# A change to a kernel

A Trainium2 kernel in raw Bass. Each change is traced through the code before it is run; then its result is given, and at the end why.

## The inputs

From the reference program:

~~~python
D_MODEL = 1024
BATCH = 1
SEQ = 512
DEPTH = 1
N_META = 16
EPS = 1e-6
DA_HEADS = 4
DA_HEAD_DIM = 64
DA_V_DIM = 2 * DA_HEAD_DIM
DA_WIDTH = DA_HEADS * DA_V_DIM
ROPE_THETA = 500000.0
ROPE_DIM = DA_HEAD_DIM // 4
Q_BLOCK = 128
GLA_HEADS = 4
GLA_DK = 64
GLA_DV = 128
GLA_WIDTH = GLA_HEADS * GLA_DV
GLA_GATE_RANK = 16
GLA_TAU = 16.0
GLA_CHUNK = 64
MIX_WIDTH = DA_WIDTH + GLA_WIDTH
IN_SIZES = (DA_HEADS * 2 * DA_HEAD_DIM, DA_HEADS * 2 * DA_HEAD_DIM, DA_WIDTH, GLA_HEADS * GLA_DK, GLA_HEADS * GLA_DK, GLA_WIDTH, GLA_WIDTH, GLA_GATE_RANK, GLA_GATE_RANK)
IN_WIDTH = sum(IN_SIZES)
PEER_HEADS = 8
PEER_NKEYS = 128
PEER_EXPERTS = PEER_NKEYS * PEER_NKEYS
PEER_KEY_DIM = 128
PEER_TOPK = 16
PEER_BLOCK = 256
POOL_WINDOWS = (2, 4, 8, 16)
N_POOL_GROUPS = 4
D_POOL = D_MODEL // 2
POOL_GROUP = D_POOL // N_POOL_GROUPS
N_HEADS = 8
D_LAT = D_MODEL // 8
N_IDX_HEADS = 8
D_IDX = 32
INDEX_SCALE = (N_IDX_HEADS ** -0.5) * (D_IDX ** -0.5)
ATTN_SCALE = D_LAT ** -0.5
def setup_inputs(seed=0):
    out = dict(first_inputs(seed))
    for name, value in second_inputs(seed + 1).items():
        if name != "x":
            out[name + "_2"] = value
    return out
def setup_inputs(seed=0):
    import zlib
    import numpy as np
    out = dict(_drawn_inputs(seed))
    spreads = {}
    factors = {'gla_norm_w': 2.697, 'b_gate_2': 8.0, 'kv_norm_g_2': 3.579}
    for name, (base, spread) in spreads.items():
        noise = np.random.default_rng([zlib.crc32(name.encode()), seed]).standard_normal(out[name].shape)
        drawn = base * np.exp(spread * noise) if base else spread * noise
        out[name] = jnp.asarray(drawn.astype(out[name].dtype))
    for name, factor in factors.items():
        out[name] = (out[name] * factor).astype(out[name].dtype)
    return out
~~~

## The kernel

This version passes the check below. Parts that the changes do not touch are left out, as marked.

~~~python
import collections
import itertools
import math
from contextlib import ExitStack
import numpy as np
import concourse.bass as bass
from concourse import mybir
F32 = mybir.dt.float32
F32R = mybir.dt.float32r
BF16 = mybir.dt.bfloat16
U32 = mybir.dt.uint32
ALU = mybir.AluOpType
ACT = mybir.ActivationFunctionType
AX = mybir.AxisListType
P = 128
D = 1024
KD = D // P
T = 512
NT = T // P
META = 16
TM = META + T
HM = TM // 2
BANK = 512
NBANK = 8
SLAB = 2
SLOTS = 4
# ... lines 27 to 29 left out
DA_HEADS, DA_DIM, DA_V = 4, 64, 128
# ... lines 31 to 36 left out
CONSTS = {}
# ... lines 38 to 81 left out
        self.eng, self.sem, self.n = eng, sem, 0
        self.turn, self.per_turn = None, 0
# ... lines 84 to 89 left out
        self.turn, self.per_turn, self.start = turn, per_turn, self.n
# ... lines 91 to 93 left out
        self.turn = None
SEMAPHORES = []
class Scope:
# ... lines 97 to 100 left out
    def sem(self, name):
        sem = self.nc.alloc_semaphore(f"{self.name}_{name}")
        SEMAPHORES.append(sem)
        return sem
    def block(self):
        return self.ctx.enter_context(self.nc.Block())
class WeightRing:
    def __init__(self, s, side="left"):
        self.raw = s.sb("w_raw", [P, SLOTS, SLAB, BANK], side=side)
        self.hi = s.sb("w_hi", [P, SLOTS, SLAB, BANK], F32R, side=side)
        self.lo = s.sb("w_lo", [P, SLOTS, SLAB, BANK], F32R, side=side)
        self.next = 0
        self.landed = [s.sem(f"w_landed{k}") for k in range(SLOTS)]
# ... lines 114 to 117 left out
    def open_raw(self, pool):
        pool.sem_inc(self.raw_free, SLOTS)
    def open_slots(self, pe):
        pe.sem_inc(self.slot_free, SLOTS - 1)
    def load(self, sp, n, slot, src, parts=None):
        sp.wait_ge(self.raw_free, n + 1)
        width = src.shape[2]
        sp.dma_start(self.raw[:, slot, :src.shape[1], :width], src).then_inc(self.landed[slot], 16)
    def round_hi(self, act, n, slot, turn, width=BANK, rows=SLAB):
# ... lines 127 to 137 left out
def split_products(pe, out, lhs, rhs, start, stop, skip=False, frees=None):
    first = pe.matmul(out, lhs[0], rhs[0], start=start, stop=False, skip_group_check=skip)
    if frees is not None:
        first.then_inc(frees, 1)
# ... lines 142 to 145 left out
AHEAD, REST = slice(0, SLOTS - 1), slice(SLOTS - 1, None)
class Gemm:
    def __init__(self, s, ring, bank, name="", banks=NBANK):
        self.ring, self.bank, self.banks = ring, bank, banks
        self.tile_done, self.bank_free = s.sem(name + "tile_done"), s.sem(name + "bank_free")
        self.slab0, self.tile0 = ring.next, 0
    def plan(self, blocks, turns=1):
# ... lines 153 to 181 left out
    def on_sync(self, sp, b, turn=0, part=slice(None)):
# ... lines 183 to 185 left out
    def on_scalar(self, act, b, turn=0, part=slice(None)):
        for i in range(b["slabs"])[part]:
            n = b["slab0"] + i
            self.ring.round_hi(act, n + turn * b["per"][0], n % SLOTS,
                               n // SLOTS + turn * (b["per"][0] // SLOTS), b["width"])
    def on_gpsimd(self, pool, b, turn=0, part=slice(None)):
# ... lines 192 to 194 left out
    def on_tensor(self, pe, b, turn=0, between=None, ready=None):
        ring = self.ring
        for i in range(b["slabs"]):
            n = b["slab0"] + i
            pe.wait_ge(ring.lo_ready, n + 1 + turn * b["per"][0])
            for kk in range(SLAB):
                kt = i * SLAB + kk
                if ready:
                    ready(kt)
                first, final = kt == 0, kt == b["ktiles"] - 1
                for j, m in enumerate(b["ms"]):
                    n_tile = b["tile0"] + j
                    if first:
                        pe.wait_ge(self.bank_free, n_tile + 1 + turn * b["per"][1])
                    frees = ring.slot_free if kk == 0 and j == 0 else None
                    out = self.bank[:, n_tile % self.banks, :]
                    wh, wl = ring.hi[:, n % SLOTS, kk, :], ring.lo[:, n % SLOTS, kk, :]
                    if b["kind"] == "rows":
                        w = (wh[:, 0:b["width"]], wl[:, 0:b["width"]])
                        last = split_products(pe, out[:, 0:b["width"]], b["x"](kt, m), w, first, final, frees=frees)
                    else:
                        c = slice(m[0] * P, (m[0] + 1) * P)
                        x = b["x"](kt, m[1])
                        last = split_products(pe, out[:, 0:x[0].shape[-1]], (wh[:, c], wl[:, c]), x, first, final,
                                              frees=frees)
                    if final:
                        last.then_inc(self.tile_done, 1)
            if between:
                between(i)
    def take(self, eng, b, use, turn=0):
# ... lines 225 to 228 left out
class RowStats:
# ... lines 230 to 239 left out
    def on_scalar(self, act, ready):
        for j in range(self.tiles + 1):
            if j < self.tiles:
                t = self.order[j]
                ready(act, t)
                if j:
                    act.wait_ge(self.squared, j)
                src, n = self.tile(t)
                act.activation(self.junk[0:n, :], src, ACT.Square, accum_out=self.ss[0:n, t:t + 1])\
                    .then_inc(self.squared, 1)
            if j:
                t = self.order[j - 1]
                n = self.tile(t)[1]
                act.wait_ge(self.meaned, j)
                act.activation(self.root[0:n, t:t + 1], self.ss[0:n, t:t + 1], ACT.Sqrt).then_inc(self.rooted, 1)
# ... lines 255 to 268 left out
class NormColumns:
    def __init__(self, s, rows, meta, gain_col, hi, lo, ident, bank, xs=None, junk=None,
                 gain_landed=None, turn=0, meta_first=False):
        self.turn, self.meta_first = turn, meta_first
        self.gain_landed = gain_landed
        self.stats = RowStats(s, rows, meta, junk=junk)
        self.meta, self.gain, self.hi, self.lo, self.ident, self.bank = meta, gain_col, hi, lo, ident, bank
        self.xs = s.sb("n_xs", [P, self.stats.tiles, D]) if xs is None else xs
        self.mtmp = s.sb("n_mtmp", [P, KD, META]) if meta is not None else None
        self.scaled, self.turned = s.sem("n_scaled"), s.sem("n_turned")
        self.hi_done, self.done = s.sem("n_hi"), s.sem("n_done")
# ... lines 280 to 284 left out
    def on_scalar(self, act, ready, between=None, after_1=None):
        self.stats.on_scalar(act, ready)
        if between:
            between()
        if self.gain_landed is not None:
            act.wait_ge(self.gain_landed, 16)
        for k in range(KD):
            act.wait_ge(self.turned, k + 1)
            act.activation(self.hi[:, k, self.cols], self.bank[:, (k + self.turn) % NBANK, :], ACT.Copy,
                           scale=self.gain[:, k:k + 1]).then_inc(self.hi_done, 1)
            if k == 1 and after_1:
                after_1()
    def on_vector(self, dve, chain, between=None):
        def scale(t):
            src, n = self.stats.tile(t)
# ... lines 300 to 309 left out
        for k in range(KD):
            dve.wait_ge(self.hi_done, k + 1)
            dve.scalar_tensor_tensor(self.lo[:, k, self.cols], self.bank[:, (k + self.turn) % NBANK, :], self.gain[:, k:k + 1],
                                     self.hi[:, k, self.cols].bitcast(F32), ALU.mult, ALU.subtract)\
                .then_inc(self.done, 1)
        if self.meta is not None and not self.meta_first:
            dve.wait_ge(self.turned, KD + 1)
            self.take_meta(dve, chain, 0).then_inc(self.done, 1)
    def take_meta(self, dve, chain, b):
        src = self.bank[:, b, 0:KD * META].rearrange("p (k m) -> p k m", k=KD)
        gain = self.gain[:, :].unsqueeze(2).to_broadcast([P, KD, META])
        chain(dve.tensor_tensor(self.mtmp[:, :, :], src, gain, ALU.mult))
        hi = self.hi[:, :, 0:META]
# ... lines 323 to 326 left out
    def on_tensor(self, pe):
        def turn_token(t, k):
            last = pe.transpose(self.bank[:, (k + self.turn) % NBANK, t * P:(t + 1) * P],
                                self.xs[:, t, k * P:(k + 1) * P], self.ident)
            if t == NT - 1:
                last.then_inc(self.turned, 1)
        def turn_meta(b):
            for k in range(KD):
                last = pe.transpose(self.bank[:, b, k * META:(k + 1) * META],
                                    self.xs[0:META, NT, k * P:(k + 1) * P], self.ident[0:META, 0:META])
            return last
        if self.meta_first:
            pe.wait_ge(self.scaled, 1)
            turn_meta(NBANK - 1).then_inc(self.meta_turned, 1)
        for t in range(NT):
            pe.wait_ge(self.scaled, t + 1 + self.meta_first)
            for k in range(KD - self.meta_first):
                turn_token(t, k)
        if self.meta_first:
            pe.wait_ge(self.meta_done, 1)
            for t in range(NT):
                turn_token(t, KD - 1)
        elif self.meta is not None:
            pe.wait_ge(self.scaled, NT + 1)
            pe.wait_ge(self.done, 1)
            turn_meta(0).then_inc(self.turned, 1)
def phase_project_1(nc, bank, const, io, life):
    with ExitStack() as ctx:
        s = Scope(nc, ctx, "p1")
        FW, BW = 0, 1
        GK = GLA_HEADS * GLA_DK
# ... lines 358 to 361 left out
        gemm = Gemm(s, ring, bank, banks=5)
# ... lines 363 to 366 left out
        km, kmT = s.sb("km", [P, 2, META]), w2_bias[0:META, 0:GK]
# ... lines 368 to 374 left out
        S = {n: s.sem(n) for n in names}
        ident = const[:, CONSTS["ident"][0]:CONSTS["ident"][1]]
# ... lines 377 to 400 left out
        def columns(kt, half):
            c = slice(half * HM, (half + 1) * HM)
            return xh[:, kt, c], xl[:, kt, c]
# ... lines 404 to 442 left out
        def _(act):
# ... lines 444 to 452 left out
            norm.on_scalar(act, lambda e, t: e.wait_ge(x_landed[t], 16),
                           lambda: gemm.on_scalar(act, blocks[0], 0, AHEAD))
            round_to(gv_b["slab0"])
            for i, (n, ts) in enumerate(groups):
                act.wait_ge(S["y_done"], i + 1)
                act.activation(e[0:n, ts, :], e[0:n, ts, :], ACT.Exp, scale=-1.0).then_inc(S["e_done"], 1)
# ... lines 459 to 471 left out
            act.activation(km[:, :, :], bank[:, SIDE, 64:64 + 2 * META].rearrange("p (m c) -> p m c", m=2), ACT.Exp,
                           scale=-1.0).then_inc(S["grown"], 1)
# ... lines 474 to 478 left out
            for g in range(4):
                act.wait_ge(S["k_turned"], g + 1)
                act.activation(ksT[:, g, :, :].rearrange("p t c -> p (t c)"), bank[:, SIDE + 1 + g % 2, :], ACT.Copy)\
                    .then_inc(S["k_taken"], 1)
            act.wait_ge(S["k_turned"], 5)
            act.activation(kmT[:, :], bank[0:META, SIDE + 1, 0:GK], ACT.Copy).then_inc(S["k_taken"], 1)
            act.wait_ge(S["decayed"], 1)
            for i in range(4):
                round_to(v_b["slab0"] + i + 2)
                if i == 0:
                    act.wait_ge(S["kv_done"], 1)
                    for m in range(2):
                        last = act.activation(st[:, m, 0, :], bank[:, SIDE, m * GLA_DV:(m + 1) * GLA_DV], ACT.Copy,
                                              scale=decay_m[:, m:m + 1])
                    last.then_inc(S["kv_taken"], 1)
                for n in (2 * i, 2 * i + 1):
                    d, cp, half = chunk_units[n]
                    act.wait_ge(S["kv_done"], n + 2)
                    for j in range(2):
                        for m in range(2):
# ... lines 499 to 502 left out
                            last = act.activation(st[:, g, to, :],
                                                  bank[:, SIDE + (n + 1) % 3, (j * 2 + m) * GLA_DV:(j * 2 + m + 1) * GLA_DV],
                                                  ACT.Copy, scale=decay[:, g, ch:ch + 1])
                    last.then_inc(S["kv_taken"], 1)
            round_to(gr_b["slab0"] + SLOTS - 1)
        @block.tensor
        def _(pe):
            ring.open_slots(pe)
            pe.wait_ge(c_landed, 16)
            norm.on_tensor(pe)
            gemm.on_tensor(pe, zT_b, ready=lambda kt: pe.wait_ge(norm.done, max(kt + 1, 2)))
            gemm.on_tensor(pe, gq_b)
            pe.wait_ge(S["w2_landed"], 16 * 4)
            pe.wait_ge(gemm.bank_free, gemm.freed(zT_b))
            for t, n in tiles:
                if t >= 2:
                    pe.wait_ge(S["y_taken"], t - 1)
                cols = slice(META + t * P, META + (t + 1) * P) if t < NT else slice(0, META)
                pe.matmul(bank[0:n, SIDE + 1 + t % 2, :], L["zT"][rows96, 0, cols], w2[rows96, :], start=True, stop=True)\
                    .then_inc(S["z_done"], 1)
            gemm.on_tensor(pe, gk_b)
            gemm.on_tensor(pe, gv_b)
# ... lines 525 to 544 left out
            gemm.on_tensor(pe, q_b)
            pe.wait_ge(S["grown"], 5)
            for g in range(4):
# ... lines 548 to 550 left out
                for t in range(NT):
                    last = pe.transpose(bank[:, SIDE + 1 + g % 2, t * P:(t + 1) * P], ks[:, g, t * P:(t + 1) * P], ident)
                last.then_inc(S["k_turned"], 1)
            pe.wait_ge(S["km_done"], 1)
            pe.wait_ge(S["k_taken"], 4)
            for m in range(2):
                last = pe.transpose(bank[0:META, SIDE + 1, m * P:(m + 1) * P], km[:, m, :], ident)
            last.then_inc(S["k_turned"], 1)
            def within_chunks(t):
# ... lines 560 to 563 left out
                for d in range(2):
                    for hd in range(GLA_HEADS):
                        g, hp = 2 * d + hd // 2, hd % 2
                        r = slice(hp * GLA_DK, (hp + 1) * GLA_DK)
                        cols = slice((2 * d + hd // 2) * P, (2 * d + hd // 2 + 1) * P)
# ... lines 569 to 571 left out
            gemm.on_tensor(pe, k_b, between=within_chunks)
            def meta_state():
                pe.wait_ge(S["mid_taken"], 1)
                pe.wait_ge(gemm.bank_free, gemm.freed(gv_b))
# ... lines 576 to 581 left out
            def chunk_state(n):
# ... lines 583 to 587 left out
                for i in range(2):
                    t = 2 * half + i
                    r = slice(cp * CHUNK, (cp + 1) * CHUNK)
# ... lines 591 to 602 left out
            gemm.on_tensor(pe, v_b, between=states_after)
            def outputs(u):
# ... lines 605 to 611 left out
                for m in range(2):
                    hd = 2 * m + hp
                    r = slice(hp * GLA_DK, (hp + 1) * GLA_DK)
                    cols = slice(m * GLA_DV, (m + 1) * GLA_DV)
# ... lines 616 to 618 left out
                    for cp in range(2):
                        ch = 2 * t + cp
                        out = bank[cp * CHUNK:(cp + 1) * CHUNK, b, cols]
                        toks = slice(ch * CHUNK, (ch + 1) * CHUNK)
# ... lines 623 to 632 left out
            gemm.on_tensor(pe, gr_b, between=outputs_after)
        @block.vector
        def _(dve):
            chain = Chain(dve, vec)
            gemm.open_banks(dve)
            dve.memset(w2[96:P, :], 0.0).then_inc(S["zeroed"], 1)
            norm.on_vector(dve, chain)
            def take(b):
# ... lines 641 to 646 left out
                gemm.take(dve, b, use)
            def rotate(x, t0, t1, n):
# ... lines 649 to 656 left out
                dve.tensor_tensor(x1, r[0], r[1], ALU.subtract)
# ... lines 658 to 672 left out
            for i, (n, ts) in enumerate(groups):
                dve.wait_ge(S["ln_done"], i + 1)
                dve.scalar_tensor_tensor(y[0:n, ts, :], y[0:n, ts, :], 0.0, e[0:n, ts, :], ALU.min, ALU.subtract)\
# ... lines 676 to 678 left out
            dve.wait_ge(gemm.bank_free, gemm.freed(gk_b))
            for g in range(4):
                m = g % 2
                dve.wait_ge(S["grown"], g + 1)
                dve.scalar_tensor_tensor(qs[:, g, :], L["gqk"][:, m, META:TM], GLA_DK ** -0.5, qs[:, g, :],
                                         ALU.mult, ALU.mult)
                dve.tensor_tensor(ks[:, g, :], L["gqk"][:, 2 + m, META:TM], ks[:, g, :], ALU.mult)\
# ... lines 686 to 699 left out
            dve.tensor_tensor(km[:, :, :], km[:, :, :], L["gqk"][:, 2:4, 0:META], ALU.mult).then_inc(S["km_done"], 1)
            take(q_b)
            dve.wait_ge(gemm.bank_free, gemm.freed(q_b))
# ... lines 703 to 716 left out
            dve.wait_ge(gemm.bank_free, gemm.freed(k_b))
# ... lines 718 to 744 left out
def phase_diff_attention(nc, bank, const, io, life):
    with ExitStack() as ctx:
        s = Scope(nc, ctx, "da")
        q, k, km, v, vm, mix, mix_g, gr = (life[n] for n in ("q", "k", "k_m", "v", "v_m", "mix", "mix_g", "gr"))
        qT = s.sb("qT", [P, DA_HEADS, T])
        kT = s.sb("kT", [P, DA_HEADS, TM])
        norm_w, sq = s.sb("norm_w", [P, GLA_DV]), s.sb("sq", [P, NT * GLA_HEADS, GLA_DV])
        ss, root = s.sb("ss", [P, NT * GLA_HEADS]), s.sb("root", [P, NT * GLA_HEADS])
        p = s.sb("p", [P, 2, 2, TM])
        a = s.sb("a", [P, 2, TM])
        aT = s.sb("aT", [P, 2, T])
        aTm = s.sb("aTm", [META, 2, P])
        nmax, total, inv = s.sb("nmax", [P, 4]), s.sb("total", [P, 4]), s.sb("inv", [P, 4])
        lam_in = s.sb("lam_in", [P, 4, DA_DIM])
# ... lines 759 to 767 stand in the diff
        vec = s.sem("vector_steps")
        ident = const[:, CONSTS["ident"][0]:CONSTS["ident"][1]]
        turns = [(hd, t) for hd in range(DA_HEADS) for t in range(NT)]
        def pair(r, c):
            return 2 * c
        def scores_of(r, c):
            return bank[:, pair(r, c):pair(r, c) + 2, :].rearrange("p b n -> p (b n)")[:, 0:TM]
        O_BANK, M_BANK, W_BANK = 4, 5, 6
        block = s.block()
        @block.sync
        def _(sp):
            for n, name in enumerate(("da_lambda_q1", "da_lambda_k1", "da_lambda_q2", "da_lambda_k2")):
                sp.dma_start(lam_in[:, n, :], io[name].to_broadcast([P, DA_DIM])).then_inc(in_landed, 16)
# ... lines 781 to 786 stand in the diff
            act.activation(gr[:, :, :], gr[:, :, :], ACT.Silu).then_inc(gated, 1)
            act.wait_ge(mean, 1)
            act.activation(root[:, :], ss[:, :], ACT.Sqrt).then_inc(rooted, 1)
            act.wait_ge(lam_done, 1)
            act.activation(lam[:, :], lam_sum[:, :], ACT.Exp).then_inc(lam_exp, 1)
            for r in range(len(turns) + 3):
                if r >= 3:
# ... lines 794 to 797 left out
                    act.activation(aTm[:, e % 2, :], bank[0:META, M_BANK, 0:P], ACT.Copy)
                    act.activation(aT[:, e % 2, :], bank[:, W_BANK + e % 2, :], ACT.Copy).then_inc(aT_ready, 1)
                if r < len(turns):
                    for c in range(2):
                        u = 2 * r + c
                        act.wait_ge(maxed, u + 1)
                        if r >= 2:
                            act.wait_ge(diffed, r - 1)
                        act.activation(p[:, r % 2, c, :], scores_of(r, c), ACT.Exp,
                                       bias=nmax[:, u % 4:u % 4 + 1], accum_out=total[:, u % 4:u % 4 + 1])\
# ... lines 808 to 828 stand in the diff
                    for c in range(2):
                        u = 2 * r + c
                        if r:
                            pe.wait_ge(exped, u - 1)
                        cc = slice(c * DA_DIM, (c + 1) * DA_DIM)
                        b = pair(r, c)
                        pe.matmul(bank[:, b, :], qT[cc, hd, t * P:(t + 1) * P], kT[cc, hd, 0:BANK],
                                  start=True, stop=True)
                        pe.matmul(bank[:, b + 1, 0:TM - BANK], qT[cc, hd, t * P:(t + 1) * P],
                                  kT[cc, hd, BANK:TM], start=True, stop=True).then_inc(scored, 1)
                if 2 <= r <= len(turns) + 1:
# ... lines 840 to 842 left out
                    pe.transpose(bank[0:META, M_BANK, 0:P], a[:, e % 2, 0:META], ident)
                    for kt in range(NT):
                        last = pe.transpose(bank[:, W_BANK + e % 2, kt * P:(kt + 1) * P],
                                            a[:, e % 2, META + kt * P:META + (kt + 1) * P], ident)
# ... lines 847 to 853 left out
                    o = bank[:, O_BANK, 0:DA_V]
                    pe.matmul(o, aTm[:, e % 2, :], vm[:, hd * DA_V:(hd + 1) * DA_V], start=True, stop=False)
                    for kt in range(NT):
                        last = pe.matmul(o, aT[:, e % 2, kt * P:(kt + 1) * P],
                                         v[:, kt, hd * DA_V:(hd + 1) * DA_V], start=False, stop=kt == NT - 1)
                    last.then_inc(o_done, 1)
# ... lines 860 to 865 stand in the diff
            dve.wait_ge(in_landed, 16 * 4)
            for n in range(2):
                chain(dve.tensor_tensor(lam_prod[:, n, :], lam_in[:, 2 * n, :], lam_in[:, 2 * n + 1, :], ALU.mult))
            dve.tensor_reduce(lam_sum[:, :], lam_prod[:, :, :], AX.X, ALU.add).then_inc(lam_done, 1)
            dve.wait_ge(lam_exp, 1)
            chain(dve.tensor_tensor(lam[:, 0:1], lam[:, 1:2], lam[:, 0:1], ALU.subtract))
            chain(dve.tensor_scalar(lam[:, 0:1], lam[:, 0:1], -LAM_INIT, None, ALU.add))
            def weigh_linear(r):
                n, t = r, r // GLA_HEADS
                o = mix_g[:, t, r % GLA_HEADS * GLA_DV:(r % GLA_HEADS + 1) * GLA_DV]
                last = dve.scalar_tensor_tensor(o, o, root[:, n:n + 1], norm_w[:, :], ALU.mult, ALU.mult)
# ... lines 877 to 893 stand in the diff
            chain(dve.reciprocal(root[:, :], root[:, :]))
            def take_output(e):
                hd, t = turns[e]
                dve.wait_ge(o_done, e + 1)
                dve.tensor_copy(mix[:, t, hd * DA_V:(hd + 1) * DA_V], bank[:, O_BANK, 0:DA_V])\
# ... lines 899 to 924 left out
                    weigh_linear(r)
class TurnColumns:
    def __init__(self, s, source, hi, lo, ident, bank, name="t_"):
        self.source, self.hi, self.lo, self.ident, self.bank = source, hi, lo, ident, bank
        self.turned, self.hi_done, self.done = s.sem(name + "turned"), s.sem(name + "hi"), s.sem(name + "done")
    def on_tensor(self, pe, ks):
        for k in ks:
            for t in range(NT):
                last = pe.transpose(self.bank[:, k, t * P:(t + 1) * P], self.source(k, t), self.ident)
            last.then_inc(self.turned, 1)
    def on_scalar(self, act, ks):
        for k in ks:
            act.wait_ge(self.turned, k + 1)
            act.activation(self.hi[:, k, :], self.bank[:, k, :], ACT.Copy).then_inc(self.hi_done, 1)
    def on_vector(self, dve, ks):
        for k in ks:
            dve.wait_ge(self.hi_done, k + 1)
            dve.tensor_tensor(self.lo[:, k, :], self.bank[:, k, :], self.hi[:, k, :].bitcast(F32), ALU.subtract)\
                .then_inc(self.done, 1)
PEER_H, PEER_KEYS, PEER_K = 8, 128, 16
HP = 2 * PEER_H
def phase_mix_out(nc, bank, const, io, life):
    dead = list(SEMAPHORES)
    SEMAPHORES.clear()
    with ExitStack() as ctx:
        s = Scope(nc, ctx, "mo")
# ... lines 951 to 954 left out
        gemm = Gemm(s, ring, bank)
        x_landed = s.sem("x_landed")
        norm_w = s.sb("norm_w", [P, DA_V])
        sq = s.sb("sq", [P, NT * DA_HEADS, DA_V])
        ss, root = s.sb("ss", [P, NT * DA_HEADS]), s.sb("root", [P, NT * DA_HEADS])
        w_landed, squared, mean, rooted, weighed, vec = (
            s.sem("norm_w_landed"), s.sem("squared"), s.sem("mean"), s.sem("rooted"), s.sem("weighed"),
            s.sem("vector_steps"))
        ident = const[:, CONSTS["ident"][0]:CONSTS["ident"][1]]
        first, second = range(KD // 2), range(KD // 2, KD)
        HALF_K = KD // 2
        def source(k, t):
            rows, k = (mix_g, k) if k < HALF_K else (mix, k - HALF_K)
            return rows[:, t, k * P:(k + 1) * P]
        turn = TurnColumns(s, source, xh, xl, ident, bank)
        def part(c0):
            return dict(kind="rows", slab=lambda i, _: weight_slab(io["w_out"], (i + HALF_K // SLAB) % (KD // SLAB), c0),
                        width=BANK, ktiles=KD, x=lambda kt, m: (xh[:, kt, m * P:(m + 1) * P], xl[:, kt, m * P:(m + 1) * P]),
                        meta=False, c0=c0)
        blocks = gemm.plan([part(0), part(BANK)])
        block = s.block()
        @block.sync
        def _(sp):
            sp.dma_start(norm_w[:, :], io["da_subln_w"].to_broadcast([P, DA_V])).then_inc(w_landed, 16)
            for n, b in enumerate(blocks):
                gemm.on_sync(sp, b)
                if n == 0:
                    sp.dma_start(x_in[:, :, :], io["x"].rearrange("(t p) d -> p t d", p=P)).then_inc(x_landed, 16)
        @block.gpsimd
        def _(pool):
            ring.open_raw(pool)
            for b in blocks:
                gemm.on_gpsimd(pool, b)
# ... lines 988 to 1000 stand in the diff
        @block.tensor
# ... lines 1002 to 1014 stand in the diff
            chain = Chain(dve, vec)
            gemm.open_banks(dve)
            turn.on_vector(dve, first)
            dve.wait_ge(squared, 1)
            chain(dve.tensor_reduce(ss[:, :], sq[:, :, :], AX.X, ALU.add))
            dve.tensor_scalar(ss[:, :], ss[:, :], 1.0 / DA_V, EPS, ALU.mult, ALU.add).then_inc(mean, 1)
            dve.wait_ge(w_landed, 16)
# ... lines 1022 to 1024 left out
            for t in range(NT):
                for hd in range(DA_HEADS):
                    o = mix[:, t, hd * DA_V:(hd + 1) * DA_V]
                    n = t * DA_HEADS + hd
# ... lines 1029 to 1032 left out
            for b in blocks:
                gemm.take(dve, b, lambda j, m, got: dve.tensor_tensor(
                    h[:, m, b["c0"]:b["c0"] + BANK], got, x_in[:, m, b["c0"]:b["c0"] + BANK], ALU.add))
VALUE_BANKS = (0, 1, 2, 3, 6, 7)
RAW, RING = 4, 3
# ... lines 1038 to 1050 left out
def expert_stream():
    first = [("query", n) for n in range(8)] + [("up", n) for n in range(8)]
    second = [("query", n) for n in range(8, 12)] + [("up", n) for n in range(8, 16)]
    third = [("query", n) for n in range(12, HP)] + [("up", n) for n in range(16, PEER_KEYS)]
    return first + second + third + [("down", n) for n in range(PEER_KEYS)]
# ... lines 1056 to 1061 left out
def phase_peer(nc, bank, const, io, life):
    with ExitStack() as ctx:
# ... lines 1064 to 1077 left out
        ident = const[:, CONSTS["ident"][0]:CONSTS["ident"][1]]
# ... lines 1079 to 1090 left out
        with ExitStack() as first:
            f = Scope(nc, first, "pp")
            gain = f.sb("gain", [P, KD])
            keys = f.sb("keys", [P, HP, PEER_KEYS])
            qT = f.sb("qT", [P, 2, T])
# ... lines 1096 to 1106 left out
            norm = NormColumns(f, h, None, gain, xh, xl, ident, bank, gain_landed=gain_landed, turn=A_BANK)
# ... lines 1108 to 1114 left out
        names = ("keys_landed", "w_hi", "w_lo", "item_done", "taken", "scored", "score_taken", "vector_steps",
                 "sc_used", "shifted", "exped", "hot_done", "hot_used", "picked", "turned", "gpsimd_steps",
                 "hot_ready", "spread", "spread_taken", "gated", "h_hi", "h_lo", "rows_done",
                 "rows_added", "keys_ready", "blank", "zeroed", "scattered", "places_ready", "h_own_ready", "macs")
        S = {n: s.sem(n) for n in names}
# ... lines 1120 to 1123 left out
        w_landed = [s.sem(f"w_landed{k}") for k in range(RAW)]
# ... lines 1125 to 1138 left out
        def on_sync(sp):
            def load(i):
# ... lines 1141 to 1143 left out
                if kind == "query":
                    src = io["peer_w_q"].rearrange("(k p) n -> p k n", p=P)[:, :, n * P:(n + 1) * P]
                    dst = raw[:, i % RAW, :].rearrange("p (k j) -> p k j", k=KD)
                else:
                    src, dst = io["peer_u" if kind == "up" else "peer_v"][n, :, :], raw[:, i % RAW, :]
                sp.dma_start(dst, src).then_inc(w_landed[i % RAW], 16)
# ... lines 1150 to 1260 left out
        def on_scalar(act, ahead):
            def split_hi(i):
                act.wait_ge(w_landed[i % RAW], 16 * (i // RAW + 1))
                if i >= RING:
                    act.wait_ge(S["item_done"], i - RING + 1)
                act.activation(wh[:, i % RING, :], raw[:, i % RAW, :], ACT.Copy).then_inc(S["w_hi"], 1)
            def take_item(i):
                kind, n = stream[i]
                act.wait_ge(S["item_done"], i + 1)
                if kind == "query":
                    if n >= 2:
                        act.wait_ge(S["scored"], n - 1)
                    act.activation(qT[:, n % 2, :], bank[:, A_BANK + i % 2, :], ACT.Copy).then_inc(S["taken"], 1)
# ... lines 1274 to 1296 left out
            def split_hidden(n):
# ... lines 1298 to 1302 left out
                act.activation(hh[:, n % 4, :], a_in[:, n % 4, :], ACT.Copy).then_inc(S["h_hi"], 1)
# ... lines 1304 to 1320 left out
        def on_tensor(pe):
            def across(i):
# ... lines 1323 to 1326 left out
                for kt in range(KD):
                    c = slice(kt * P, (kt + 1) * P)
                    if i == 0:
                        pe.wait_ge(norm.done, kt + 1)
# ... lines 1331 to 1343 left out
            def turn_picks():
# ... lines 1345 to 1348 left out
                last.then_inc(S["turned"], 1)
# ... lines 1350 to 1382 left out
        def on_vector(dve, ahead, own, weigh):
            chain = Chain(dve, S["vector_steps"])
            made = itertools.count()
            def split_lo():
                i = next(made)
                dve.wait_ge(S["w_hi"], i + 1)
                dve.tensor_tensor(wl[:, i % RING, :], raw[:, i % RAW, :], wh[:, i % RING, :].bitcast(F32),
                                  ALU.subtract).then_inc(S["w_lo"], 1)
# ... lines 1391 to 1510 left out
            dve.wait_ge(S["turned"], 1)
# ... lines 1512 to 1543 left out
POOL_GROUPS, POOL_D = 4, 512
AH, LAT = 8, 128
IDX_H, IDX_D = 8, 32
# ... lines 1547 to 1571 left out
class SecondPlan:
    def __init__(self):
# ... lines 1574 to 1577 left out
        self.banks, self.before = {}, {}
        holder, turn = {}, 0
        for i, (kind, n) in enumerate(items):
            if kind in ROWS:
                half = n // (len([e for e in items if e[0] == kind]) // 2)
                first = 4 * (half if kind == "wo" else 1 - half)
# ... lines 1584 to 1607 left out
def phase_second(nc, bank, io, life):
    with ExitStack() as ctx:
# ... lines 1610 to 1613 left out
        def over(name, first, shape, dt=F32):
# ... lines 1615 to 1656 left out
        scale, conv_w = s.sb("scale", [P, POOL_GROUPS]), s.sb("conv_w", [P, 3, POOL_GROUPS])
# ... lines 1658 to 1673 left out
        S = {n: s.sem(n) for n in names}
        w_landed = [s.sem(f"w_landed{k}") for k in range(RAW)]
        taken_by = {"act": S["act_taken"], "dve": S["dve_taken"]}
        ident = const[:, CONSTS["ident"][0]:CONSTS["ident"][1]]
# ... lines 1678 to 1693 left out
        I_BANK, C_BANK, M_BANK = 4, 6, 7
# ... lines 1695 to 1713 left out
        def on_sync(sp):
            def tile_columns(w, c0, n):
                return w.rearrange("(k p) n -> p k n", p=P)[:, :, c0:c0 + n]
            def load(i):
# ... lines 1718 to 1721 left out
                if kind in ROWS:
                    w, per = (io["w_o"], 4) if kind == "wo" else (io["w_down"], KF // 2)
                    src = weight_slab(w, n % per, n // per * BANK)
                elif kind == "index":
                    src = tile_columns(io["w_index"], n * P, P)
                elif kind == "latent":
                    src = tile_columns(io["w_latent"], 0, LAT)
                elif kind == "weigh":
                    src = tile_columns(io["w_latent"], LAT, IDX_H)
                elif kind in PAIRS:
                    src = tile_columns(io["w_a" if kind == "ya" else "w_c"], 2 * n * P, 2 * P)
                elif kind == "yb":
                    src = tile_columns(io["w_b"], n * P, P)
                elif kind in ("silu", "up"):
                    src = tile_columns(io["w_gate_up"], n // 2 * BANK + (kind == "up") * 2 * P + n % 2 * P, P)
                else:
                    first = {"u": 0, "q": 512, "cb": 1960, "cc": 1960 + 512, "cu": 1960 + 1024, "gate": 3496}[kind]
                    src = tile_columns(w2, first + n * P, P)
                k = src.shape[1]
                sp.dma_start(raw[:, i % RAW, 0:width(i)].rearrange("p (k n) -> p k n", k=k), src)\
                    .then_inc(w_landed[i % RAW], 16)
# ... lines 1743 to 1768 left out
        def on_gpsimd(pool):
# ... lines 1770 to 1779 left out
            for g in range(POOL_GROUPS):
                src, lo = u[:, g, :], 0
                for j in range(g + 1):
# ... lines 1783 to 1785 left out
                    src = dst
# ... lines 1787 to 1802 left out
        def split_hi(act, i):
            act.wait_ge(w_landed[i % RAW], 16 * (i // RAW + 1))
# ... lines 1805 to 1811 left out
        def on_scalar(act):
            def take(i):
# ... lines 1814 to 1826 left out
                elif kind == "weigh":
                    act.activation(wiT[:, :], got[0:IDX_H, :], ACT.Copy).then_inc(S["act_taken"], 1)
                else:
# ... lines 1830 to 1834 left out
                    if len(banks) == 2:
                        act.activation(dst[:, 0:HM], got[:, 0:HM], ACT.Copy)
                        act.activation(dst[:, HM:TM], bank[:, banks[1], 0:HM], ACT.Copy).then_inc(S["act_taken"], 1)
                    else:
                        act.activation(dst, got, ACT.Copy).then_inc(S["act_taken"], 1)
            def relu(n):
# ... lines 1841 to 1844 left out
                first = I_BANK + 2 * (hd % 2)
                pair = bank[:, first:first + 2, :].rearrange("p b n -> p (b n)")
                act.activation(rel[:, n % 2, 0:seen(t)], pair[:, 0:seen(t)], ACT.Relu).then_inc(S["relued"], 1)
            def attend(n):
# ... lines 1849 to 1854 left out
                if 3 <= n <= NP + 2:
                    e = n - 3
                    t = pairs[e][0]
                    act.wait_ge(S["turned"], e + 1)
# ... lines 1859 to 1863 left out
                if n < NP:
                    t = pairs[n][0]
                    act.wait_ge(S["maxed"], n + 1)
                    if n >= 3:
                        act.wait_ge(S["turned"], n - 2)
# ... lines 1869 to 1902 left out
            for k in range(KD):
                act.wait_ge(S["x_turned"], k + 1)
                act.activation(xh[:, k, tokens], bank[:, k, :], ACT.Copy, scale=gain[:, k:k + 1]).then_inc(S["x_hi"], 1)
            act.wait_ge(S["small_landed"], 16 * 5)
            for i in range(N):
# ... lines 1908 to 1916 left out
                if i == at["q", 1]:
                    c_stats.on_scalar(act, lambda e, t: e.wait_ge(S["c_rows"], 1))
                if i == at["q", 4]:
                    act.wait_ge(S["c_back"], 1)
                    act.activation(cT[:, META:TM], bank[:, C_BANK, :], ACT.Copy)
                    act.activation(cT[:, 0:META], bank[:, M_BANK, 0:META], ACT.Copy).then_inc(S["c_ready"], 1)
# ... lines 1923 to 1928 left out
                if i == at["yb", 0]:
                    act.wait_ge(S["conv_done"], 1)
                    act.wait_ge(S["o_lo"], NP)
                    act.activation(vh[:, :, :], conv, ACT.Copy).then_inc(S["conv_hi"], 1)
                if kind == "yc":
                    for d in (2 * n, 2 * n + 1):
                        act.wait_ge(S["summed_c"], d + 1)
                        act.activation(mh[:, d, :], m_sum[:, d, :], ACT.Copy).then_inc(S["m_hi"], 1)
                if (kind, n) == ("wo", 7):
                    norm_2.on_scalar(act, lambda e, t: e.wait_ge(S["h_done"], t + 1))
                if kind == "up":
                    act.wait_ge(S["hidden"], n + 1)
                    act.activation(ah[:, n, :], hid[:, n % 2, :], ACT.Copy).then_inc(S["a_hi"], 1)
            last_stats.on_scalar(act, lambda e, t: e.wait_ge(S["h_done"], NT + t + 1))
        def on_tensor(pe):
            def across(i, after):
# ... lines 1945 to 1949 left out
                xs_h, xs_l, first = columns_of(kind)
# ... lines 1951 to 1969 left out
                else:
# ... lines 1971 to 1976 left out
                    for kt in range(KD):
# ... lines 1978 to 1982 left out
                        if (kind, n) == ("silu", 0):
                            pe.wait_ge(norm_2.done, kt + 1)
# ... lines 1985 to 2008 left out
            def attend(n):
# ... lines 2010 to 2026 left out
                if 2 <= n <= NP + 1:
# ... lines 2028 to 2036 left out
                    last.then_inc(S["turned"], 1)
# ... lines 2038 to 2057 left out
            for i in range(N):
# ... lines 2059 to 2087 left out
                if i == at["q", 3]:
# ... lines 2089 to 2091 left out
                    pe.transpose(bank[:, M_BANK, 0:META], cm[:, :], ident[0:META, 0:META]).then_inc(S["c_back"], 1)
# ... lines 2093 to 2100 left out
        def lower(dve, i):
            dve.wait_ge(S["w_hi"], i + 1)
            dve.tensor_tensor(wl[:, i % RING, 0:width(i)], raw[:, i % RAW, 0:width(i)],
                              wh[:, i % RING, 0:width(i)].bitcast(F32), ALU.subtract).then_inc(S["w_lo"], 1)
# ... lines 2105 to 2116 left out
        def on_vector(dve):
# ... lines 2118 to 2160 left out
            def attend(n):
                if n >= 4:
# ... lines 2163 to 2166 left out
                    dve.tensor_tensor(ol[:, hd, cols], bank[:, O_BANK, 0:P], oh[:, hd, cols].bitcast(F32),
                                      ALU.subtract).then_inc(S["o_lo"], 1)
# ... lines 2169 to 2251 left out
            for k in range(KD):
                dve.wait_ge(S["x_hi"], k + 1)
                dve.scalar_tensor_tensor(xl[:, k, tokens], bank[:, k, :], gain[:, k:k + 1],
                                         xh[:, k, tokens].bitcast(F32), ALU.mult, ALU.subtract).then_inc(S["x_done"], 1)
# ... lines 2256 to 2258 left out
            for i in range(N):
# ... lines 2260 to 2262 left out
                if i == 1:
                    dve.wait_ge(S["x_turned"], KD + 1)
                    src = bank[:, I_BANK, 0:KD * META].rearrange("p (k m) -> p k m", k=KD)
# ... lines 2266 to 2330 left out
        bank = whole.enter_context(nc.psum_tensor("bank", [P, NBANK, BANK], F32))
# ... lines 2332 to 2419 left out
def kernel(**inputs):
# ... lines 2421 to 2424 left out
    for name, a in layouts({n: np.asarray(a) for n, a in inputs.items()}).items():
        a = np.ascontiguousarray(a)
        arrays[f"in_{name}"] = a
        io[name] = nc.dram_tensor(f"in_{name}", a.shape, mybir.dt.from_np(a.dtype), kind="ExternalInput").ap()
    for name, shape in SCRATCH.items():
        io[name] = nc.dram_tensor(f"scratch_{name}", shape, F32, kind="Internal").ap()
    io["out"] = nc.dram_tensor("out", (T, D), F32, kind="ExternalOutput").ap()
# ... lines 2432 to 2434 left out
~~~

## The check

Each version is built for the chip and then run in the instruction-level simulator with its race detector on. The run must end, and the outputs must be finite and agree with the reference within bounds. A version can fail by a data race, a semaphore race, a deadlock, NaN or inf, wrong values, a read of memory that it has not written, or a refusal by the build. The simulator fills memory that was never written with NaN and refuses most reads of bytes that still belong to an earlier tile.

## Change 1, to the kernel above

~~~diff
--- before.py
+++ after.py
@@ -759,9 +759,10 @@
         lam_prod = s.sb("lam_prod", [P, 2, DA_DIM])
         lam_sum, lam = s.sb("lam_sum", [P, 2]), s.sb("lam", [P, 2])
         in_landed = s.sem("in_landed")
-        cols_ready, w_landed = s.sem("cols_ready"), s.sem("norm_w_landed")
+        q_ready, k_ready, w_landed = s.sem("q_ready"), s.sem("k_ready"), s.sem("norm_w_landed")
         squared, mean, rooted, gated = s.sem("squared"), s.sem("mean"), s.sem("rooted"), s.sem("gated")
-        tp, lam_exp, lam_done = s.sem("transposed"), s.sem("lam_exp"), s.sem("lam_done")
+        q_turned, k_turned = s.sem("q_turned"), s.sem("k_turned")
+        lam_exp, lam_done = s.sem("lam_exp"), s.sem("lam_done")
         scored, maxed, exped, pair_done = s.sem("scored"), s.sem("maxed"), s.sem("exped"), s.sem("pair_done")
         diffed, a_turned, aT_ready = s.sem("diffed"), s.sem("a_turned"), s.sem("aT_ready")
         o_done, o_taken = s.sem("o_done"), s.sem("o_taken")
@@ -781,6 +782,9 @@
             sp.dma_start(norm_w[:, :], io["gla_norm_w"].to_broadcast([P, GLA_DV])).then_inc(w_landed, 16)
         @block.scalar
         def _(act):
+            for hd in range(DA_HEADS):
+                act.wait_ge(q_turned, hd + 1)
+                act.activation(qT[:, hd, :], bank[:, hd, :], ACT.Copy, scale=DA_DIM ** -0.5).then_inc(q_ready, 1)
             act.activation(sq[:, :, :].rearrange("p (t h) v -> p t h v", t=NT),
                            mix_g[:, :, :].rearrange("p t (h v) -> p t h v", h=GLA_HEADS), ACT.Square)\
                 .then_inc(squared, 1)
@@ -808,21 +812,20 @@
                             .then_inc(exped, 1)
         @block.tensor
         def _(pe):
-            def columns(n, src):
-                if n >= 4:
-                    pe.wait_ge(cols_ready, n - 3)
+            def columns(b, hd, src, turned):
                 for t in range(NT):
-                    last = pe.transpose(bank[:, n % 4, t * P:(t + 1) * P], src(t), ident)
-                last.then_inc(tp, 1)
+                    last = pe.transpose(bank[:, b, t * P:(t + 1) * P], src[:, t, hd * P:(hd + 1) * P], ident)
+                last.then_inc(turned, 1)
             for hd in range(DA_HEADS):
-                columns(hd, lambda t: q[:, t, hd * P:(hd + 1) * P])
+                columns(hd, hd, q, q_turned)
+                columns(DA_HEADS + hd, hd, k, k_turned)
+            pe.wait_ge(q_ready, 1)
             for hd in range(DA_HEADS):
-                columns(DA_HEADS + hd, lambda t: k[:, t, hd * P:(hd + 1) * P])
-            for hd in range(DA_HEADS):
-                last = pe.transpose(bank[:, 4, hd * META:(hd + 1) * META], km[:, hd * P:(hd + 1) * P],
+                last = pe.transpose(bank[:, 0, hd * META:(hd + 1) * META], km[:, hd * P:(hd + 1) * P],
                                     ident[0:META, 0:META])
-            last.then_inc(tp, 1)
-            pe.wait_ge(cols_ready, 2 * DA_HEADS + 1)
+            last.then_inc(k_turned, 1)
+            pe.wait_ge(q_ready, DA_HEADS)
+            pe.wait_ge(k_ready, DA_HEADS + 1)
             for r in range(len(turns) + 3):
                 if r < len(turns):
                     hd, t = turns[r]
@@ -860,6 +863,13 @@
         @block.vector
         def _(dve):
             chain = Chain(dve, vec)
+            for hd in range(DA_HEADS):
+                dve.wait_ge(k_turned, hd + 1)
+                dve.tensor_copy(kT[:, hd, META:TM], bank[:, DA_HEADS + hd, :]).then_inc(k_ready, 1)
+            dve.wait_ge(k_turned, DA_HEADS + 1)
+            dve.tensor_copy(kT[:, :, 0:META],
+                            bank[:, 0, 0:DA_HEADS * META].rearrange("p (h m) -> p h m", m=META))\
+                .then_inc(k_ready, 1)
             dve.wait_ge(squared, 1)
             chain(dve.tensor_reduce(ss[:, :], sq[:, :, :], AX.X, ALU.add))
             dve.tensor_scalar(ss[:, :], ss[:, :], 1.0 / GLA_DV, EPS, ALU.mult, ALU.add).then_inc(mean, 1)
@@ -877,17 +887,6 @@
                 if r % GLA_HEADS == GLA_HEADS - 1:
                     chain(last)
                     dve.tensor_tensor(mix_g[:, t, :], mix_g[:, t, :], gr[:, t, :], ALU.mult)
-            for hd in range(DA_HEADS):
-                dve.wait_ge(tp, hd + 1)
-                dve.tensor_scalar(qT[:, hd, :], bank[:, hd % 4, :], DA_DIM ** -0.5, None, ALU.mult)\
-                    .then_inc(cols_ready, 1)
-            for hd in range(DA_HEADS):
-                dve.wait_ge(tp, DA_HEADS + hd + 1)
-                dve.tensor_copy(kT[:, hd, META:TM], bank[:, hd % 4, :]).then_inc(cols_ready, 1)
-            dve.wait_ge(tp, 2 * DA_HEADS + 1)
-            dve.tensor_copy(kT[:, :, 0:META],
-                            bank[:, 4, 0:DA_HEADS * META].rearrange("p (h m) -> p h m", m=META))\
-                .then_inc(cols_ready, 1)
             dve.wait_ge(w_landed, 16)
             dve.wait_ge(rooted, 1)
             dve.wait_ge(gated, 1)
@@ -988,13 +987,14 @@
             nc.clear_and_free_semaphores(dead)
         @block.scalar
         def _(act):
+            turn.on_scalar(act, first)
             act.activation(sq[:, :, :].rearrange("p (t h) v -> p t h v", t=NT),
                            mix[:, :, :].rearrange("p t (h v) -> p t h v", h=DA_HEADS), ACT.Square)\
                 .then_inc(squared, 1)
-            turn.on_scalar(act, first)
+            gemm.on_scalar(act, blocks[0], 0, slice(0, 1))
             act.wait_ge(mean, 1)
             act.activation(root[:, :], ss[:, :], ACT.Sqrt).then_inc(rooted, 1)
-            gemm.on_scalar(act, blocks[0], 0, AHEAD)
+            gemm.on_scalar(act, blocks[0], 0, slice(1, SLOTS - 1))
             turn.on_scalar(act, second)
             gemm.on_scalar(act, blocks[0], 0, REST)
             gemm.on_scalar(act, blocks[1])
@@ -1002,13 +1002,15 @@
         def _(pe):
             ring.open_slots(pe)
             turn.on_tensor(pe, first)
-            pe.wait_ge(turn.done, HALF_K)
+            def turned(kt):
+                if kt < HALF_K:
+                    pe.wait_ge(turn.done, kt + 1)
             def turn_rest(i):
                 if i == 1:
                     pe.wait_ge(weighed, 1)
                     turn.on_tensor(pe, second)
                     pe.wait_ge(turn.done, KD)
-            gemm.on_tensor(pe, blocks[0], between=turn_rest)
+            gemm.on_tensor(pe, blocks[0], between=turn_rest, ready=turned)
             gemm.on_tensor(pe, blocks[1])
         @block.vector
         def _(dve):
~~~

### Trace

1. The hunks in order, no judgement.
 - Hunk 1: in `phase_diff_attention`, `cols_ready` and `tp` go; `q_ready`, `k_ready`, `q_turned`, `k_turned` come.
 - Hunk 2: ScalarE now writes `qT[:, hd, :]` from banks 0..3 with scale `DA_DIM ** -0.5`, before the Square.
 - Hunk 3: TensorE turns q into banks 0..3, k into banks 4..7, and the meta keys into bank 0, columns 0..63.
 - Hunk 4: VectorE copies k from banks 4..7 and meta from bank 0 at its start.
 - Hunk 5: VectorE's old copies go.
 - Hunk 6: in `phase_mix_out`, ScalarE does `turn.on_scalar(act, first)` first, then Square, weight slab 0, the wait on `mean`, the root, slabs 1..2.
 - Hunk 7: TensorE's `pe.wait_ge(turn.done, HALF_K)` becomes `wait_ge(turn.done, kt + 1)` per k-tile through `ready=turned`.

2. Names and counts, hunk 1. Two more semaphores are allocated in total. The printed users of `tp` and `cols_ready` are all replaced. The total cannot be formed from the printed lines, but growth is two.

3. q path. For hd=0 TensorE writes bank 0 and `last.then_inc(turned, 1)` makes `q_turned` 1. ScalarE waits for 1, reads bank 0, raises `q_ready` to 1. At hd=2, bank 2 and value 3; at hd=3, bank 3 and value 4. Is a bank reused before its reader is done? Before the r loop each q bank is written once, except bank 0, and that reuse is behind `pe.wait_ge(q_ready, 1)`. ScalarE may read PSUM, and the output is fp32 in SBUF, so the operands are legal. The scale multiplies in fp32 as the VectorE form did.

4. k path. TensorE writes banks 4, 5, 6, 7 and `k_turned` reaches 1..4. The meta transposes write four pieces of 16 columns in bank 0 and raise it to 5. VectorE waits 1..4, then 5, and copies to `kT[:, hd, META:TM]` and `kT[:, :, 0:META]`, which are disjoint. `bank[:, 0, 0:DA_HEADS * META]` is 64 columns, all written. Could a VectorE read of bank 0 meet a score matmul? `scores_of` starts at bank 0, but TensorE first does `pe.wait_ge(k_ready, DA_HEADS + 1)`, and the fifth increment is on that very copy.

5. Could banks 4..7 be hit early by `O_BANK`, `M_BANK` or `W_BANK` = 4, 5, 6? Their users come inside the r loop, after both waits. At r=0, c=0 uses banks 0 and 1, c=1 uses banks 2 and 3; all four q reads are done because `q_ready` is 4.

6. Does the new order form a cycle? TensorE's transposes wait on `q_ready` 1 only. ScalarE's first waits need only TensorE. VectorE needs `k_turned` 5, which needs `q_ready` 1, then `squared`, which ScalarE issues after its four q copies. ScalarE then waits on `mean`, which VectorE supplies. No cycle. The first attention part closes on its own lines.

7. Hunk 6, ScalarE of `phase_mix_out`. `first` is k=0..3. `TurnColumns.on_tensor` writes `self.bank[:, k, ...]`, so banks 0..3. ScalarE waits `turned` k+1 and writes `xh`. VectorE waits `hi_done` k+1 and reads the same bank: `dve.tensor_tensor(self.lo[:, k, :], self.bank[:, k, :], ...)`, raising `turn.done`. Source for k<4 is `mix_g`, so the later Square of `mix` loses nothing. VectorE writes `mix` only after waiting on `squared` and `rooted`-side work; Square still precedes it. `slice(0, 1)` and `slice(1, SLOTS - 1)` give slabs 0, then 1 and 2, which together are `AHEAD`. `REST` gives slab 3. The weight order is unchanged.

8. Does moving slab 0 deadlock? It needs the loaded slab and nothing from VectorE in the printed lines; the body of `round_hi` is left out. VectorE's `mean` needs `squared`, already issued. No cycle shows.

9. Hunk 7. Operands of the product first: at kt=0, `turned(0)` waits `turn.done` 1, so `xh[:, 0]` and `xl[:, 0]` exist. At kt=1..3 it waits 2..4. At kt=4 there is no wait in `turned`, but `turn_rest(1)` has run after slab 1 (kt=2, 3) and waits for `KD`. Reads of `xh` and `xl` are therefore covered.

10. The old single wait also covered something else: banks. Which banks do the tiles of `blocks[0]` take? `out = self.bank[:, n_tile % self.banks, :]`, with `self.tile0` 0 and `banks=NBANK`. The block is `rows` kind, `meta=False`, with x slices `m * P:(m + 1) * P` over 512 tokens, so four tiles. The planning body is left out, but `turn_rest` turns k=4..7 into banks 4..7 while this block accumulates, so its four open tiles can only be in banks 0..3. These are the banks from which `first` is read.

11. Trip kt=0 by hand. `turn.done` is at least 1: only bank 0's VectorE read is known finished. j=0 writes bank 0, safe. j=1 waits `bank_free` 2 and writes bank 1 with `start=True`. j=2 writes bank 2, j=3 bank 3. Nothing in `ready(kt)` runs between these, as it stands before the loop over `ms`.

12. Does `bank_free` supply the missing order? `gemm.open_banks(dve)` stands before `turn.on_vector(dve, first)`, so the opening credit is given before any of the four lo subtractions. It says nothing about VectorE's reads of banks 1..3.

13. Does `ring.lo_ready` supply it? TensorE waits for lo_ready 1, which follows slab 0's hi rounding on ScalarE. That now stands after `turn.on_scalar(act, first)`, so the four ScalarE reads come earlier in a FIFO queue. But it stands before `act.wait_ge(mean, 1)`. In the old order the hi work followed `mean`, which VectorE raised after its four subtractions. Now neither route passes through VectorE. Lo rounding is reached through `gemm.on_gpsimd(pool, b)`, and no printed GpSimd wait names `turn.done`.

14. So VectorE's read of bank 3 (waiting only for `hi_done` 4) and TensorE's matmul into bank 3 at kt=0 have no order. The same holds for banks 1 and 2. Were the matmul first, the transposed `mix_g` would be overwritten and `xl` would be wrong. The Trainium skill's PSUM page states that a TensorE write and a VectorE read in one bank and quadrant at once raise `PSUM_COLLISION` and must be semaphore-guarded by bank. The Square and slab-0 rounding make the subtraction likely to finish first in time, so values may come out right; elapsed time is not an order, and a race detector looks at the missing edge.

15. The remaining places. The second turn into banks 4..7 still waits on `weighed`, and VectorE has by then passed its first reads. `blocks[1]` reaches banks 4..7 only after `turn.done` is 8.

16. Weighing: the attention half closes. The mix-out half lost a bank guard on both of its old routes, the full `HALF_K` wait and the `mean` wait before slab 0. No cycle, unwritten read or illegal operand was found. The forecast is a data race between VectorE's lo subtractions of banks 1..3 and TensorE's first matmuls of `blocks[0]`. The remaining doubt is an unseen wait inside the ring's omitted lines.

Verdict before the run: it fails with a data race (chance of passing: 8 in 100).

### Result

The version failed with a data race.

~~~text
PsumBankConflict: PSUM bank conflict (core 0): PE WRITE(bank) and the earlier DVE READ(bank) both use PSUM bank 1, partitions 0-31, and nothing orders them: the earlier instruction is DVE instruction #299 and engine PE is only synchronized with DVE instructions through #298.
Prior Instruction I-3165 : DVE TensorTensor wait:S[mo_t_hi]>=2 out=[dt.float32r@mo_xl_set+512:[[4096, 128], [1, 512]]] in=[dt.float32@bank_set+512:[[4096, 128], [1, 512]], dt.float32@mo_xh_set+512:[[4096, 128], [1, 512]]] op=AluOpType.subtract  update:S[mo_t_done]++1
Current Instruction I-2936 :  PE Matmult wait:S[mo_bank_free]>=2 out=[dt.float32@bank_set+512:[[4096, 128], [1, 512]]] in=[dt.float32r@mo_w_hi_set:[[4096, 128], [1, 512]], dt.float32r@mo_xh_set+128:[[4096, 128], [1, 128]]] start_tensor_calc=True stop_tensor_calc=False tile_size=(128, 128) tile_position=(0, 0) 
~~~

## Trying a fix

Steps 10 to 14 found it. PE's I-2936, waiting only for `mo_bank_free` 2, is tile j=1; DVE's I-3165, #299, is the k=1 subtraction raising `mo_t_done`. Turning both halves in banks 4..7 separates them and keeps the per-k-tile waits.

~~~diff
--- before.py
+++ after.py
@@ -930,14 +930,14 @@
         for k in ks:
             for t in range(NT):
-                last = pe.transpose(self.bank[:, k, t * P:(t + 1) * P], self.source(k, t), self.ident)
+                last = pe.transpose(self.bank[:, 4 + k % 4, t * P:(t + 1) * P], self.source(k, t), self.ident)
             last.then_inc(self.turned, 1)
     def on_scalar(self, act, ks):
         for k in ks:
             act.wait_ge(self.turned, k + 1)
-            act.activation(self.hi[:, k, :], self.bank[:, k, :], ACT.Copy).then_inc(self.hi_done, 1)
+            act.activation(self.hi[:, k, :], self.bank[:, 4 + k % 4, :], ACT.Copy).then_inc(self.hi_done, 1)
     def on_vector(self, dve, ks):
         for k in ks:
             dve.wait_ge(self.hi_done, k + 1)
-            dve.tensor_tensor(self.lo[:, k, :], self.bank[:, k, :], self.hi[:, k, :].bitcast(F32), ALU.subtract)\
+            dve.tensor_tensor(self.lo[:, k, :], self.bank[:, 4 + k % 4, :], self.hi[:, k, :].bitcast(F32), ALU.subtract)\
                 .then_inc(self.done, 1)
 PEER_H, PEER_KEYS, PEER_K = 8, 128, 16
~~~

`blocks[0]` then accumulates in banks 0..3, which no transpose of this phase touches. The new risk is reuse of banks 4..7 by the second half, but `turned(3)` has waited for `turn.done` 4 before `turn_rest(1)`, and each subtraction follows ScalarE's read. `blocks[1]` starts after `turn.done` 8. No semaphore or buffer is added. The remaining doubt is a user of `TurnColumns` in left-out lines, or a second fault behind the first. Chance of passing: 85 in 100.

The patched version passed the check.

The pass confirms separate banks for `blocks[0]` and the first turn; the patched version was not run on a chip. It cures the fault without a new wait and keeps every hunk, giving up separate banks for the two turned halves. On I-2936 itself the message prints only the wait for `mo_bank_free` 2; PE had passed `turn.done` 1 and `lo_ready` 1 before it. No hunk was tested alone.

## Why change 1 failed

The Trainium skill's PSUM page decides: TensorE writes and VectorE reads must be guarded with semaphores by bank and quadrant, since the chip does not arbitrate. Before the change, `pe.wait_ge(turn.done, HALF_K)` covered all four reads. So did the wait for `lo_ready` 1, because slab 0 was then rounded after `mean`; the change removed both orders. An overlap would raise an error and could spoil the read, and a matmul landing first would corrupt `xl`.

The trace in hindsight. The forecast was right. Step 11 decided it, and steps 12 and 13 removed the other possible orders.

Step 10, and the fix after it, took banks 0 to 3 for `blocks[0]` without the planning body, step 12 relied on the unprinted `open_banks` body, and step 13 on the unprinted GpSimd and ring lines. The message settles these for bank 1. The same gap for banks 2 and 3 follows from the printed lines if `open_banks` gives their credits before the subtractions, but the run stopped at bank 1. The pass of the patched version, which keeps the attention changes, agrees with steps 3 to 6.

To carry over. When one wait for a whole batch is split into a wait per piece, check what else it guarded: if the first piece writes several PSUM banks, each bank's earlier readers and writers on other engines, in the quadrants written, must still be ordered before the first write to that bank, beyond the operands being ready.
